# A change to a kernel

A Trainium2 kernel in Tile. Each change is traced through the code before it is run; then its result is given, and at the end why.

## The inputs

From the reference program:

~~~python
D_MODEL = 1024
BATCH = 1
SEQ = 512
DEPTH = 2
HEAD_DIM = 64
HEADS_A = 8
VDIM_A = 2 * HEAD_DIM
WIDTH_A = HEADS_A * VDIM_A
DILATED_GROUPS = ((128, 1), (512, 4), (2048, 16))
N_GROUPS_B = 3
HEADS_PER_GROUP_B = 4
HEADS_B = N_GROUPS_B * HEADS_PER_GROUP_B
WIDTH_B = HEADS_PER_GROUP_B * HEAD_DIM
D_FF = 4 * D_MODEL
ROPE_THETA = 500000.0
ROT_FRACTION = 4
Q_BLOCK = 128
EPS = 1e-6
NEG_INF = -1e30
Q_A_COLS = HEADS_A * 2 * HEAD_DIM
K_A_COLS = HEADS_A * 2 * HEAD_DIM
V_A_COLS = HEADS_A * VDIM_A
QKV_B_COLS = HEADS_B * HEAD_DIM
GATE_COLS = 2 * D_MODEL
IN_COLS = Q_A_COLS + K_A_COLS + V_A_COLS + 3 * QKV_B_COLS + GATE_COLS
IN_SPLITS = (
    Q_A_COLS,
    Q_A_COLS + K_A_COLS,
    Q_A_COLS + K_A_COLS + V_A_COLS,
    Q_A_COLS + K_A_COLS + V_A_COLS + QKV_B_COLS,
    Q_A_COLS + K_A_COLS + V_A_COLS + 2 * QKV_B_COLS,
    Q_A_COLS + K_A_COLS + V_A_COLS + 3 * QKV_B_COLS,
)
kernel_name = "hybrid_diffattn_dilated_encoder"
def setup_inputs(seed: int = 0) -> dict:
    key = jax.random.key(seed)
    ks = jax.random.split(key, 20)
    D = D_MODEL
    nrm = lambda k, shape, s: jax.random.normal(k, shape, jnp.float32) * s
    x = nrm(ks[0], (BATCH, SEQ, D), 1.0)
    c = nrm(ks[1], (BATCH, D), 1.0)
    offsets = jax.random.randint(ks[2], (BATCH, 1), 0, 1024, dtype=jnp.int32)
    positions = (jnp.arange(SEQ, dtype=jnp.int32)[None, :] + offsets).astype(jnp.int32)
    return {
        "x": x,
        "c": c,
        "positions": positions,
        "ada_w": nrm(ks[3], (DEPTH, D, 6 * D), D ** -0.5),
        "ada_b": nrm(ks[4], (DEPTH, 6 * D), 0.02),
        "norm_mix_g": 1.0 + nrm(ks[5], (DEPTH, D), 0.02),
        "norm_mlp_g": 1.0 + nrm(ks[6], (DEPTH, D), 0.02),
        "w_in": nrm(ks[7], (DEPTH, D, IN_COLS), D ** -0.5),
        "qk_gain_a": 1.0 + nrm(ks[8], (DEPTH, 2, HEAD_DIM), 0.02),
        "lambda_a": nrm(ks[9], (DEPTH, 4, HEAD_DIM), 0.1),
        "subln_g_a": 1.0 + nrm(ks[10], (DEPTH, VDIM_A), 0.02),
        "qk_gain_b": 1.0 + nrm(ks[11], (DEPTH, 2, HEAD_DIM), 0.02),
        "w_branch_a": nrm(ks[12], (DEPTH, WIDTH_A, D), WIDTH_A ** -0.5),
        "w_branch_b": nrm(ks[13], (DEPTH, WIDTH_B, D), WIDTH_B ** -0.5),
        "gate_bias": nrm(ks[14], (DEPTH, GATE_COLS), 0.02),
        "w_out": nrm(ks[15], (DEPTH, D, D), D ** -0.5),
        "w_mlp_up": nrm(ks[16], (DEPTH, D, D_FF), D ** -0.5),
        "w_mlp_down": nrm(ks[17], (DEPTH, D_FF, D), D_FF ** -0.5),
    }
def setup_inputs(seed=0):
    import zlib
    import numpy as np
    out = dict(_drawn_inputs(seed))
    spreads = {}
    factors = {'norm_mix_g': 8.0,
     'norm_mlp_g': 2.74,
     'qk_gain_a': 8.0,
     'lambda_a': 8.0,
     'subln_g_a': 8.0,
     'qk_gain_b': 8.0,
     'gate_bias': 8.0}
    for name, (base, spread) in spreads.items():
        noise = np.random.default_rng([zlib.crc32(name.encode()), seed]).standard_normal(out[name].shape)
        drawn = base * np.exp(spread * noise) if base else spread * noise
        out[name] = __import__('jax').numpy.asarray(drawn.astype(out[name].dtype))
    for name, factor in factors.items():
        out[name] = (out[name] * factor).astype(out[name].dtype)
    return out
~~~

## The kernel

This version passes the check below. Parts that the changes do not touch are left out, as marked.

~~~python
import math
from contextlib import ExitStack
import numpy as np
import concourse.bass as bass
import concourse.tile as tile
from concourse import mybir
from concourse._compat import with_exitstack
F32 = mybir.dt.float32
R32 = mybir.dt.float32r
BF = mybir.dt.bfloat16
I32 = mybir.dt.int32
AF = mybir.ActivationFunctionType
OP = mybir.AluOpType
AX = mybir.AxisListType
DEPTH = 2
D = 1024
NT = 4
KT = 8
HEADS = 8
NFF = 32
FCH = 4
EPS = 1e-6
NEG = -1e30
ROT = 16
THETA = 500000.0
NB_Q = 14
def _pi_parts():
    two_pi = 2.0 * math.pi
    c1 = round(two_pi * 2.0 ** 8) / 2.0 ** 8
    c2 = round((two_pi - c1) * 2.0 ** 19) / 2.0 ** 19
    c3 = two_pi - c1 - c2
    return c1, c2, c3
@with_exitstack
def trunk(ctx, tc, x, c, pos, ada_w, ada_b, g_mix, g_mlp, w_qkv, w_gate, gain_a, gain_b, lam_a,
          subln, w_ba, w_bb, gate_b, w_out, w_up, w_down, out):
    nc = tc.nc
    pool = lambda name, bufs=1, space=bass.MemoryType.SB: ctx.enter_context(
        tc.tile_pool(name=name, bufs=bufs, space=space))
    PS = bass.MemoryType.PSUM
    consts = pool("consts")
    smallp = pool("small", 24)
    bigp = pool("big", 26)
    rawp = pool("raw", 4)
    wp = pool("w", 5)
    halfp = pool("half", 6)
    pp = pool("p", 2)
    sp = pool("scr", 2)
    accp = pool("acc", 3, PS)
    ssp = pool("ss", 1, PS)
    tpp = pool("tp", 2, PS)
    pvp = pool("pv", 1, PS)
    dram = pool("dram", 1, bass.MemoryType.DRAM)
    def nosync(after, before):
        tc.add_manual_dep(after.ins, before.ins.name,
# ... lines 55 to 60 stand in the diff
    cbc = consts.tile([128, D], F32, name="cbc")
    nc.sync.dma_start(cbc, bass.AP(tensor=c.tensor, offset=c.offset, ap=[[0, 128], [1, D]]))
    ii = consts.tile([128, 128], F32, name="ii")
    nc.gpsimd.iota(ii, pattern=[[-1, 128]], base=0, channel_multiplier=1,
                   allow_small_or_imprecise_dtypes=True)
    ident = consts.tile([128, 128], F32, name="ident")
    nc.vector.tensor_scalar(ident, ii, 0, None, op0=OP.is_equal)
    identr = consts.tile([128, 128], R32, name="identr")
    nc.vector.tensor_copy(identr, ident)
    half_neg = consts.tile([128, 8], F32, name="half_neg")
    nc.vector.memset(half_neg, -0.5)
    xr = {}
    def load_x(t, src):
        xt = big([128, D], F32, "xt")
        nc.sync.dma_start(xt, src[t])
        return xt
    modT, nscale, nlam, sg, gb = {}, {}, {}, {}, {}
    for l in range(DEPTH):
        modT[l] = consts.tile([128, 48], F32, name=f"modT{l}")
    silu_i = [nc.scalar.activation(cbc, cbc, AF.Silu)]
    adab = {}
    for l in range(DEPTH):
        adab[l] = consts.tile([128, 48], F32, name=f"adab{l}")
        nc.sync.dma_start(adab[l], ada_b[l])
    def ada(l, j):
        raw = rawp.tile([128, D], F32, name="raw", tag="raw")
        nc.sync.dma_start(raw, ada_w[l, j])
        nc.vector.tensor_tensor_reduce(raw, raw, cbc, 1.0, adab[l][:, j:j + 1], OP.mult, OP.add,
                                       modT[l][:, j:j + 1])
    gnorm = {}
    for l in range(DEPTH):
        for m, src in ((0, g_mix), (1, g_mlp)):
            gnorm[l, m] = consts.tile([128, KT], F32, name=f"gn{l}{m}")
            nc.sync.dma_start(gnorm[l, m], src[l])
    post = consts.tile([128, NT], I32, name="post")
    nc.sync.dma_start(post, pos)
    lamt, gaint = {}, {}
    for l in range(DEPTH):
        lamt[l] = sp.tile([128, 4, 64], F32, name="lamt", tag="y")
        nc.sync.dma_start(lamt[l], bass.AP(tensor=lam_a.tensor, offset=lam_a.offset + l * 256,
                                           ap=[[0, 128], [1, 256]]))
        gaint[l] = consts.tile([128, 2, 2, 64], F32, name=f"gain{l}")
        for i, g in enumerate((gain_a, gain_b)):
            nc.sync.dma_start(gaint[l][:, i], bass.AP(tensor=g.tensor, offset=g.offset + l * 128,
                                                      ap=[[0, 128], [1, 128]]))
        sg[l] = consts.tile([128, 1], F32, name=f"sg{l}")
        nc.sync.dma_start(sg[l], subln[l])
        gb[l] = consts.tile([128, 16], F32, name=f"gb{l}")
        nc.sync.dma_start(gb[l], gate_b[l])
    lam_init = {l: 0.8 - 0.6 * math.exp(-0.3 * l) for l in range(DEPTH)}
    for l in range(DEPTH):
        d2 = small([128, 2], "d2")
        lj = sp.tile([128, 2, 64], F32, name="lj", tag="sq")
        lv = lamt[l].rearrange("p (a b) d -> p a b d", b=2)
        nc.vector.tensor_mul(lj, lv[:, :, 0], lv[:, :, 1])
        nc.vector.reduce_sum(d2, lj, axis=AX.X)
        e2 = small([128, 2], "e2")
        silu_i.append(nc.scalar.activation(e2, d2, AF.Exp))
        nlam[l] = consts.tile([128, 1], F32, name=f"nlam{l}")
        nc.vector.tensor_sub(nlam[l], e2[:, 1:2], e2[:, 0:1])
        nc.vector.tensor_scalar(nlam[l], nlam[l], -lam_init[l], None, op0=OP.add)
        nc.vector.tensor_scalar(sg[l], sg[l], 1.0 - lam_init[l], None, op0=OP.mult)
    posf = consts.tile([128, NT], F32, name="posf")
    nc.vector.tensor_copy(posf, post)
    inv_freq = (THETA ** (-np.arange(0, ROT, 2) / ROT)).astype(np.float32)
    ang = consts.tile([128, NT, 8], F32, name="ang")
    for i in range(8):
        nc.vector.tensor_scalar(ang[:, :, i], posf, float(inv_freq[i]), None, op0=OP.mult)
    magic = 1.5 * 2.0 ** 23
    kk = consts.tile([128, NT, 8], F32, name="kk")
    ka = consts.tile([128, NT, 8], F32, name="ka")
    kb = consts.tile([128, NT, 8], F32, name="kb")
    nc.vector.tensor_scalar(kk, ang, 1.0 / (2.0 * math.pi), magic, op0=OP.mult, op1=OP.add)
    nc.vector.tensor_scalar(kk, kk, -magic, None, op0=OP.add)
    nc.vector.tensor_scalar(ka, kk, 1.0 / 2048.0, magic, op0=OP.mult, op1=OP.add)
    nc.vector.tensor_scalar(ka, ka, -magic, 2048.0, op0=OP.add, op1=OP.mult)
    nc.vector.tensor_sub(kb, kk, ka)
    for cp in _pi_parts():
        for kx in (ka, kb):
            nc.vector.scalar_tensor_tensor(ang, kx, -float(cp), ang, op0=OP.mult, op1=OP.add)
    lim = 3.1415925
    nc.vector.tensor_scalar(ang, ang, lim, -lim, op0=OP.min, op1=OP.max)
    sn = consts.tile([128, NT, 8], F32, name="sn")
    cs = consts.tile([128, NT, 8], F32, name="cs")
    silu_i.append(nc.scalar.activation(sn, ang, AF.Sin))
    nc.vector.scalar_tensor_tensor(kk, ang, -1.0, ang, op0=OP.mult, op1=OP.min)
    nc.vector.tensor_scalar(kk, kk, math.pi / 2.0, None, op0=OP.add)
    silu_i.append(nc.scalar.activation(cs, kk, AF.Sin))
    nsn = consts.tile([128, NT, 8], F32, name="nsn")
    nc.vector.tensor_scalar(nsn, sn, -1.0, None, op0=OP.mult)
    GT = consts.tile([128, NT, 4, 64], F32, name="GT")
    ST = consts.tile([128, NT, 2, 4, 16], F32, name="ST")
    def tables(l):
        g = gaint[l]
        nc.gpsimd.tensor_scalar(g[:, :, 0], g[:, :, 0], 0.125, None, op0=OP.mult)
        g4 = g.rearrange("p a b d -> p (a b) d")
        nc.gpsimd.tensor_copy(GT, g4[:, None].to_broadcast([128, NT, 4, 64]))
        for hf in range(2):
            nc.gpsimd.tensor_mul(
                GT[:, :, :, 8 * hf:8 * hf + 8],
                g4[:, None, :, 8 * hf:8 * hf + 8].to_broadcast([128, NT, 4, 8]),
                cs[:, :, None].to_broadcast([128, NT, 4, 8]))
            for ab in range(2):
                for qk in range(2):
                    nc.gpsimd.tensor_mul(
                        ST[:, :, ab, 2 * qk:2 * qk + 2, 8 * hf:8 * hf + 8],
                        g[:, ab, qk, 8 - 8 * hf:16 - 8 * hf][:, None, None].to_broadcast([128, NT, 2, 8]),
                        (nsn, sn)[hf][:, :, None].to_broadcast([128, NT, 2, 8]))
    mask0 = consts.tile([128, 7, 128], BF, name="mask0")
    mask12 = consts.tile([128, 2, 128], BF, name="mask12")
    def masks():
        mf = pp.tile([128, 7, 128], F32, name="mf", tag="p")
        nc.gpsimd.iota(mf, pattern=[[-1, 7], [-4, 128]], base=3, channel_multiplier=4,
                       allow_small_or_imprecise_dtypes=True)
        nc.vector.scalar_tensor_tensor(mf, mf, -1.0, mf, op0=OP.mult, op1=OP.max)
        nc.vector.tensor_scalar(mask0, mf, 64.0, NEG, op0=OP.is_gt, op1=OP.mult)
        nc.vector.scalar_tensor_tensor(mf[:, 0], ii, -1.0, ii, op0=OP.mult, op1=OP.max)
        nc.vector.tensor_scalar(mask12[:, 0], mf[:, 0], 64.0, NEG, op0=OP.is_gt, op1=OP.mult)
        nc.vector.tensor_scalar(mf[:, 1], ii, 0.25, magic, op0=OP.mult, op1=OP.add)
        nc.vector.tensor_scalar(mf[:, 1], mf[:, 1], -magic, -4.0, op0=OP.add, op1=OP.mult)
        nc.vector.tensor_add(mf[:, 1], mf[:, 1], ii)
        nc.vector.tensor_scalar(mf[:, 1], mf[:, 1], 0.0, -1.0, op0=OP.is_equal, op1=OP.add)
        nc.vector.tensor_scalar(mask12[:, 1], mf[:, 1], -NEG, None, op0=OP.mult)
    def split_w(src, n=1024, scale=None):
        raw = rawp.tile([128, 1024], F32, name="raw", tag="raw")
        nc.sync.dma_start(raw[:, :n], src)
        hi = wp.tile([128, 1024], R32, name="wh", tag="wh")
        lo = wp.tile([128, 1024], R32, name="wl", tag="wl")
        if scale is None:
            nc.scalar.activation(hi[:, :n], raw[:, :n], AF.Copy)
            nc.vector.tensor_sub(lo[:, :n], raw[:, :n], hi[:, :n].bitcast(F32))
        else:
            nc.scalar.activation(hi[:, :n], raw[:, :n], AF.Copy, scale=scale)
            nc.vector.scalar_tensor_tensor(lo[:, :n], raw[:, :n], scale, hi[:, :n].bitcast(F32),
# ... lines 195 to 203 stand in the diff
    def norm(l, m, t, xt, aT, hT):
        n = pp.tile([128, D], F32, name="n", tag="p")
        ms = small([128, 1], "ms")
        rs = small([128, 1], "rs")
        nc.scalar.activation(n, xt, AF.Square, scale=1.0 / 32.0, accum_out=ms)
        rsq(rs, ms, 1)
        nc.scalar.activation(n, xt, AF.Copy, scale=rs)
        bT = modT[l][:, 24 * m:24 * m + 8]
# ... lines 212 to 218 stand in the diff
                cols = slice(128 * t, 128 * t + 128)
                nc.vector.tensor_scalar(h32[:, k], tp[:, k], aT[:, kt:kt + 1], bT[:, kt:kt + 1],
                                        op0=OP.mult, op1=OP.add)
                nc.scalar.activation(hT[kt][:, 0, cols], h32[:, k], AF.Copy)
                nc.vector.tensor_sub(hT[kt][:, 1, cols], h32[:, k], hT[kt][:, 0, cols].bitcast(F32))
    def affine(l, m):
        aT = small([128, KT], "aT")
        sc = modT[l][:, 24 * m + 8:24 * m + 16]
        nc.vector.scalar_tensor_tensor(aT, sc, 1.0, gnorm[l, m], op0=OP.add, op1=OP.mult)
        return aT
    def grow(l, m):
        g = pp.tile([128, D], F32, name="grow", tag="p")
        for q in range(2):
# ... lines 232 to 351 stand in the diff
                    e[:, 0:4].rearrange("p a b -> p (a b)"), s[:, 0],
                    mask0[:, 3 - t:7 - t].rearrange("p a b -> p (a b)"),
                    -1.0, 1e38, OP.add, OP.min, n1)
                nc.vector.tensor_tensor_reduce(
# ... lines 356 to 383 stand in the diff
            wh, wl, c0 = w[i]
            cw = slice(c0, c0 + 128)
            mm3(ps, wh[:, cw], wl[:, cw], srcT[kt][:, 0], srcT[kt][:, 1], i == 0, i == len(kts) - 1)
        return ps
    NRAW = 3
    for i in range(16):
        ada(0, (i % 2) * 8 + i // 2)
    tables(0)
    masks()
    for l in range(DEPTH):
        aT = affine(l, 0)
        hT = [big([128, 2, 512], R32, "hT") for _ in range(KT)]
        for t in range(NT):
            if l == 0:
                xr[t] = load_x(t, x)
            norm(l, 0, t, xr[t], aT, hT)
        if l == 0:
# ... lines 401 to 435 stand in the diff
                wb = split_w(w_bb[l, j // 4])
            psb = proj_T([(wb[0], wb[1], 256 * (j % 4) + 128 * k) for k in range(2)], range(2), obT)
            za = sp.tile([128, 512], F32, name="za", tag="f512", bufs=6)
            zb = sp.tile([128, 512], F32, name="zb", tag="f512", bufs=6)
            nc.vector.tensor_mul(za, psa, gt[:, 0])
            nc.vector.tensor_mul(zb, psb, gt[:, 1])
            nc.gpsimd.tensor_add(za, za, zb)
            z = big([128, 2, 512], R32, "zT")
            nc.scalar.activation(z[:, 0], za, AF.Copy)
            nc.vector.tensor_sub(z[:, 1], za, z[:, 0].bitcast(F32))
            zT.append(z)
        if l + 1 < DEPTH:
            tables(l + 1)
        for cc in range(2):
            w = [split_w(w_out[l, cc, i]) for i in range(4)]
            cs_ = slice(512 * cc, 512 * cc + 512)
            for t in range(NT):
                if cc == 0:
                    x1[t] = load_x(t, xsrc)
                ps = acc()
                tk = slice(128 * t, 128 * t + 128)
                for kt in range(KT):
                    wh, wl = w[kt // 2]
                    cw = slice(512 * (kt % 2), 512 * (kt % 2) + 512)
                    mm3(ps, zT[kt][:, 0, tk], zT[kt][:, 1, tk], wh[:, cw], wl[:, cw], kt == 0, kt == KT - 1)
                d = sp.tile([128, 512], F32, name="d", tag="f512", bufs=6)
                nc.vector.tensor_mul(d, ps, gm[:, cs_])
                nc.vector.tensor_add(x1[t][:, cs_], x1[t][:, cs_], d)
        aT = affine(l, 1)
        hT = [big([128, 2, 512], R32, "hF") for _ in range(KT)]
        for t in range(NT):
            norm(l, 1, t, x1[t], aT, hT)
# ... lines 468 to 470 left out
        for fc in range(NFF // FCH):
            uT = []
            for f in range(FCH):
                j = fc * FCH + f
                wh, wl = split_w(w_up[l, j])
                ps = acc()
                halves = 2 if j < 3 else 1
                for hv in range(halves):
                    wd = 512 // halves
                    hs = slice(hv * wd, hv * wd + wd)
                    for kt in range(KT):
                        kc = slice(128 * kt, 128 * kt + 128)
                        mm3(ps[:, hs], wh[:, kc], wl[:, kc], hT[kt][:, 0, hs], hT[kt][:, 1, hs],
                            kt == 0, kt == KT - 1)
                r = sp.tile([128, 512], F32, name="r", tag="f512", bufs=6)
                q = sp.tile([128, 512], F32, name="q", tag="f512", bufs=6)
                u = big([128, 2, 512], R32, "uT")
                nc.scalar.activation(r, ps, AF.Relu)
                nc.vector.scalar_tensor_tensor(q, ps, 0.0, r, op0=OP.max, op1=OP.mult)
                nc.scalar.activation(u[:, 0], q, AF.Copy)
                nc.vector.tensor_sub(u[:, 1], q, u[:, 0].bitcast(F32))
                uT.append(u)
            for cc in range(2):
                w = [split_w(w_down[l, fc, cc, i]) for i in range(2)]
                cs_ = slice(512 * cc, 512 * cc + 512)
                for t in range(NT):
                    ps = acc()
                    tk = slice(128 * t, 128 * t + 128)
                    for f in range(FCH):
                        wh, wl = w[f // 2]
                        cw = slice(512 * (f % 2), 512 * (f % 2) + 512)
                        mm3(ps, uT[f][:, 0, tk], uT[f][:, 1, tk], wh[:, cw], wl[:, cw], f == 0, f == FCH - 1)
                    d = sp.tile([128, 512], F32, name="d", tag="f512", bufs=6)
                    nc.vector.tensor_mul(d, ps, gf[:, cs_])
                    last = fc == NFF // FCH - 1
                    (nc.vector if last else nc.gpsimd).tensor_add(x1[t][:, cs_], x1[t][:, cs_], d)
                    if last and l == DEPTH - 1:
                        nc.sync.dma_start(out[t, :, cs_], x1[t][:, cs_])
            if l + 1 < DEPTH:
                for i in range(6):
                    ada(l + 1, fc * 6 + i)
        if l + 1 < DEPTH:
            for t in range(NT):
                nc.sync.dma_start(x2d[t], x1[t])
                xr[t] = x1[t]
_ORDER = ["x", "c", "pos", "ada_w", "ada_b", "g_mix", "g_mlp", "w_qkv", "w_gate", "gain_a", "gain_b",
          "lam_a", "subln", "w_ba", "w_bb", "gate_b", "w_out", "w_up", "w_down"]
def _layout(i):
    C = np.ascontiguousarray
    a = {}
    a["x"] = C(np.asarray(i["x"])[0].reshape(128, NT, D).transpose(1, 0, 2))
    a["c"] = C(i["c"])
    a["pos"] = C(np.asarray(i["positions"])[0].reshape(128, NT))
    a["ada_w"] = C(np.asarray(i["ada_w"]).transpose(0, 2, 1)).reshape(DEPTH, 48, 128, D)
    a["ada_b"] = C(np.asarray(i["ada_b"]).reshape(DEPTH, 48, 128).transpose(0, 2, 1))
    a["g_mix"] = C(np.asarray(i["norm_mix_g"]).reshape(DEPTH, KT, 128).transpose(0, 2, 1))
    a["g_mlp"] = C(np.asarray(i["norm_mlp_g"]).reshape(DEPTH, KT, 128).transpose(0, 2, 1))
    w = np.asarray(i["w_in"]).reshape(DEPTH, 4, 2, 128, -1)
    starts = [[o + 128 * h for o in (0, 1024, 2048)] for h in range(HEADS)]
    for hf in range(2):
        for g in range(3):
            starts.append([o + 256 * g + 128 * hf for o in (3072, 3840, 4608)])
    pieces = []
    for st in starts:
        pc = np.concatenate([w[..., s:s + 128] for s in st], axis=-1)
        pieces.append(pc.transpose(0, 1, 3, 2, 4).reshape(DEPTH, 4, 128, 768))
    a["w_qkv"] = C(np.stack(pieces, axis=1))
    def stationary(m):
        dd, k, n = m.shape
        return C(m.reshape(dd, k // 128, 128, n // 128, 128).transpose(0, 3, 2, 1, 4)).reshape(
            dd, n // 128, 128, k)
    def moving(m):
        dd, k, n = m.shape
        return C(m.reshape(dd, k // 256, 2, 128, n // 512, 512).transpose(0, 4, 1, 3, 2, 5)).reshape(
            dd, n // 512, k // 256, 128, 1024)
    a["w_gate"] = stationary(np.asarray(i["w_in"])[:, :, 5376:])
    a["w_ba"] = stationary(np.asarray(i["w_branch_a"]))
    a["w_bb"] = C(stationary(np.asarray(i["w_branch_b"])).reshape(DEPTH, 2, 4, 128, 256)
                  .transpose(0, 1, 3, 2, 4)).reshape(DEPTH, 2, 128, 1024)
    a["w_out"] = moving(np.asarray(i["w_out"]))
    a["w_up"] = stationary(np.asarray(i["w_mlp_up"]))
    wd = moving(np.asarray(i["w_mlp_down"]))
    nf = NFF // FCH
    a["w_down"] = C(wd.reshape(DEPTH, 2, nf, FCH // 2, 128, 1024).transpose(0, 2, 1, 3, 4, 5))
    a["gain_a"] = C(i["qk_gain_a"])
    a["gain_b"] = C(i["qk_gain_b"])
# ... lines 557 to 560 left out
def kernel(**inputs):
# ... lines 562 to 566 left out
    for name in _ORDER:
        arrays[f"in_{name}"] = a[name]
        args.append(nc.dram_tensor(f"in_{name}", a[name].shape, mybir.dt.from_np(a[name].dtype),
                                   kind="ExternalInput").ap())
    args.append(nc.dram_tensor("out_x", (NT, 128, D), F32, kind="ExternalOutput").ap())
# ... lines 572 to 576 left out
~~~

## The check

Each version is built for the chip and then run in the instruction-level simulator with its race detector on. The run must end, and the outputs must be finite and agree with the reference within bounds. A version can fail by a data race, a semaphore race, a deadlock, NaN or inf, wrong values, a read of memory that it has not written, or a refusal by the build. The simulator fills memory that was never written with NaN and refuses most reads of bytes that still belong to an earlier tile. Tile gives a tile its slot at its first write; tiles of one tag take their slots in the order in which the code first writes them, while other ready work may be reordered; a deadlock over slots is found when the kernel is built.

## Change 1, to the kernel above

~~~diff
--- before.py
+++ after.py
@@ -55,6 +55,14 @@
                           mybir.DependencyInfo(mybir.DependencyClass.NoSync,
                                                mybir.DependencyReason.DATA), reason="order")
     small = lambda shape, name: smallp.tile(shape, F32, name=name, tag="s")
+    chain = {"on": False, "last": None}
+    def pe(ins):
+        if chain["on"] and chain["last"] is not None:
+            nosync(ins, chain["last"])
+        chain["last"] = ins
+        return ins
+    matmul = lambda *a, **k: pe(nc.tensor.matmul(*a, **k))
+    transpose = lambda *a: pe(nc.tensor.transpose(*a))
     big = lambda shape, dt, name: bigp.tile(shape, dt, name=name, tag="big")
     acc = lambda: accp.tile([128, 512], F32, name="acc", tag="acc")
     tps = lambda: tpp.tile([128, 4, 128], F32, name="tp", tag="tp")
@@ -195,9 +203,9 @@
                                            op0=OP.mult, op1=OP.subtract)
         return hi, lo
     def mm3(o, sh, sl, mh, ml, start, stop):
-        nc.tensor.matmul(o, sh, mh, start=start, stop=False)
-        nc.tensor.matmul(o, sh, ml, start=False, stop=False)
-        nc.tensor.matmul(o, sl, mh, start=False, stop=stop)
+        matmul(o, sh, mh, start=start, stop=False)
+        matmul(o, sh, ml, start=False, stop=False)
+        matmul(o, sl, mh, start=False, stop=stop)
     def rsq(o, a, n):
         nc.gpsimd.tensor_scalar(a, a, EPS, None, op0=OP.add)
         nc.gpsimd.tensor_tensor(o, a, half_neg[:, :n], op=OP.pow)
@@ -212,7 +220,7 @@
         for q in range(2):
             tp = tps()
             for k in range(4):
-                nc.tensor.transpose(tp[:, k], n[:, (4 * q + k) * 128:(4 * q + k + 1) * 128], ident)
+                transpose(tp[:, k], n[:, (4 * q + k) * 128:(4 * q + k + 1) * 128], ident)
             h32 = sp.tile([128, 4, 128], F32, name="h32", tag="f512", bufs=6)
             for k in range(4):
                 kt = 4 * q + k
@@ -232,120 +240,153 @@
             tp = tps()
             for k in range(4):
                 j = 24 * m + 16 + 4 * q + k
-                nc.tensor.transpose(tp[:, k], modT[l][:, j:j + 1].to_broadcast([128, 128]), ident)
+                transpose(tp[:, k], modT[l][:, j:j + 1].to_broadcast([128, 128]), ident)
             nc.scalar.activation(g[:, 512 * q:512 * q + 512], tp.rearrange("p a b -> p (a b)"), AF.Copy)
         return g
     def qkv(l, p, ab, hT):
-        w = [split_w(w_qkv[l, p, i], 768) for i in range(4)]
-        q2 = big([128, 2, 512], R32, "q2")
-        k2 = big([128, 2, 512], R32, "k2")
-        kl = halfp.tile([128, 512], R32, name="kl", tag="half")
-        v = halfp.tile([128, NT, 128], F32, name="v", tag="half")
-        for t in range(NT):
-            ps = acc()
+        w, kv = [], []
+        def load():
+            w.extend(split_w(w_qkv[l, p, i], 768) for i in range(4))
+        def begin():
+            kv.extend([big([128, 2, 512], R32, "q2"), big([128, 2, 512], R32, "k2"),
+                       halfp.tile([128, 512], R32, name="kl", tag="half"),
+                       halfp.tile([128, NT, 128], F32, name="v", tag="half")])
+        def slot(t):
+            st = {}
             tk = slice(128 * t, 128 * t + 128)
-            for kt in range(KT):
-                wh, wl = w[kt // 2]
-                cw = slice(384 * (kt % 2), 384 * (kt % 2) + 384)
-                mm3(ps[:, :384], hT[kt][:, 0, tk], hT[kt][:, 1, tk], wh[:, cw], wl[:, cw],
-                    kt == 0, kt == KT - 1)
-            ps4 = ps[:, :256].rearrange("p (a d) -> p a d", d=64)
-            sq = sp.tile([128, 4, 64], F32, name="sq", tag="sq")
-            nc.scalar.activation(sq, ps4, AF.Square, scale=0.125)
-            ms = small([128, 4], "ms4")
-            rs = small([128, 4], "rs4")
-            nc.vector.reduce_sum(ms, sq, axis=AX.X)
-            rsq(rs, ms, 4)
-            y = sp.tile([128, 4, 64], F32, name="y", tag="y")
-            g = GT[:, t, 2 * ab:2 * ab + 2][:, :, None].to_broadcast([128, 2, 2, 64])
-            nc.vector.tensor_mul(y.rearrange("p (a b) d -> p a b d", b=2),
-                                 ps4.rearrange("p (a b) d -> p a b d", b=2), g)
-            sw = sp.tile([128, 4, 2, 8], F32, name="sw")
-            nc.vector.tensor_mul(sw, ps4[:, :, :16].rearrange("p a (h d) -> p a h d", h=2)[:, :, ::-1],
-                                 ST[:, t, ab].rearrange("p a (h d) -> p a h d", h=2))
-            nc.scalar.activation(v[:, t], ps[:, 256:384], AF.Copy)
-            nc.gpsimd.tensor_add(y[:, :, :16], y[:, :, :16], sw.rearrange("p a h d -> p a (h d)"))
-            nc.vector.tensor_mul(y, y, rs[:, :, None].to_broadcast([128, 4, 64]))
-            T = sp.tile([128, 10, 64], R32, name="T", tag="T")
-            nc.scalar.activation(T[:, 0:4:3], y[:, 0:2], AF.Copy)
-            nc.scalar.activation(T[:, 4:8].rearrange("p (a b) d -> p a b d", b=2),
-                                 y[:, 2:4, None].to_broadcast([128, 2, 2, 64]), AF.Copy)
-            nc.vector.tensor_sub(T[:, 1:3], y[:, 0:2], T[:, 0:4:3].bitcast(F32))
-            nc.vector.tensor_sub(T[:, 8:10], y[:, 2:4], T[:, 4:8:2].bitcast(F32))
-            Tb = T.rearrange("p a d -> p (a d)")
-            tp = tps()
-            for i in range(4):
-                nc.tensor.transpose(tp[:, i].bitcast(R32), Tb[:, 128 * i:128 * i + 128], identr)
-            nc.scalar.activation(q2[:, :, tk], tp[:, 0:2], AF.Copy)
-            nc.scalar.activation(k2[:, :, tk], tp[:, 2:4], AF.Copy)
-            tp = tps()
-            nc.tensor.transpose(tp[:, 0].bitcast(R32), Tb[:, 512:640], identr)
-            nc.vector.tensor_copy(kl[:, tk], tp[:, 0])
-        return q2, k2, kl, v
+            def part(k0, k1):
+                if k0 == 0:
+                    if t == 0:
+                        begin()
+                    st["ps"] = acc()
+                for kt in range(k0, k1):
+                    wh, wl = w[kt // 2]
+                    cw = slice(384 * (kt % 2), 384 * (kt % 2) + 384)
+                    mm3(st["ps"][:, :384], hT[kt][:, 0, tk], hT[kt][:, 1, tk], wh[:, cw], wl[:, cw],
+                        kt == 0, kt == KT - 1)
+                if k1 == KT:
+                    st["T"] = after(st["ps"])
+            def after(ps):
+                v = kv[3]
+                ps4 = ps[:, :256].rearrange("p (a d) -> p a d", d=64)
+                sq = sp.tile([128, 4, 64], F32, name="sq", tag="sq")
+                nc.scalar.activation(sq, ps4, AF.Square, scale=0.125)
+                ms = small([128, 4], "ms4")
+                rs = small([128, 4], "rs4")
+                nc.vector.reduce_sum(ms, sq, axis=AX.X)
+                rsq(rs, ms, 4)
+                y = sp.tile([128, 4, 64], F32, name="y", tag="y")
+                g = GT[:, t, 2 * ab:2 * ab + 2][:, :, None].to_broadcast([128, 2, 2, 64])
+                nc.vector.tensor_mul(y.rearrange("p (a b) d -> p a b d", b=2),
+                                     ps4.rearrange("p (a b) d -> p a b d", b=2), g)
+                sw = sp.tile([128, 4, 2, 8], F32, name="sw")
+                nc.vector.tensor_mul(sw, ps4[:, :, :16].rearrange("p a (h d) -> p a h d", h=2)[:, :, ::-1],
+                                     ST[:, t, ab].rearrange("p a (h d) -> p a h d", h=2))
+                nc.scalar.activation(v[:, t], ps[:, 256:384], AF.Copy)
+                nc.gpsimd.tensor_add(y[:, :, :16], y[:, :, :16], sw.rearrange("p a h d -> p a (h d)"))
+                nc.vector.tensor_mul(y, y, rs[:, :, None].to_broadcast([128, 4, 64]))
+                T = sp.tile([128, 10, 64], R32, name="T", tag="T")
+                nc.scalar.activation(T[:, 0:4:3], y[:, 0:2], AF.Copy)
+                nc.scalar.activation(T[:, 4:8].rearrange("p (a b) d -> p a b d", b=2),
+                                     y[:, 2:4, None].to_broadcast([128, 2, 2, 64]), AF.Copy)
+                nc.vector.tensor_sub(T[:, 1:3], y[:, 0:2], T[:, 0:4:3].bitcast(F32))
+                nc.vector.tensor_sub(T[:, 8:10], y[:, 2:4], T[:, 4:8:2].bitcast(F32))
+                return T.rearrange("p a d -> p (a d)")
+            def turn():
+                q2, k2, kl, _ = kv
+                tp = tps()
+                for i in range(4):
+                    transpose(tp[:, i].bitcast(R32), st["T"][:, 128 * i:128 * i + 128], identr)
+                nc.scalar.activation(q2[:, :, tk], tp[:, 0:2], AF.Copy)
+                nc.scalar.activation(k2[:, :, tk], tp[:, 2:4], AF.Copy)
+                tp = tps()
+                transpose(tp[:, 0].bitcast(R32), st["T"][:, 512:640], identr)
+                nc.vector.tensor_copy(kl[:, tk], tp[:, 0])
+            return {"parts": [lambda: part(0, 3), lambda: part(3, 6), lambda: part(6, 8)], "turn": turn}
+        return {"kv": kv, "load": load, "slots": [slot(t) for t in range(NT)]}
     last_exp = [None]
     def scores(o, c, qt, kv, ks):
         q2, k2, kl, _ = kv
-        nc.tensor.matmul(o, q2[:, c, qt], k2[:, c, ks], start=True, stop=False)
+        matmul(o, q2[:, c, qt], k2[:, c, ks], start=True, stop=False)
         r = slice(64 * c, 64 * c + 64)
-        nc.tensor.matmul(o, q2[r, c, qt], kl[r, ks], start=False, stop=True)
+        matmul(o, q2[r, c, qt], kl[r, ks], start=False, stop=True)
     def to_T(src, dst):
         tp = tps()
         for t in range(NT):
-            nc.tensor.transpose(tp[:, t], src[:, t], ident)
+            transpose(tp[:, t], src[:, t], ident)
         tpf = tp.rearrange("p a b -> p (a b)")
         nc.scalar.activation(dst[:, 0], tpf, AF.Copy)
         nc.vector.tensor_sub(dst[:, 1], tpf, dst[:, 0].bitcast(F32))
     def att_a(l, kv, oaT):
-        v = kv[3]
-        pv = pvp.tile([128, NT, 128], F32, name="pv", tag="pv")
-        r0 = small([128, NT], "r0")
-        so = small([128, NT], "so")
-        for t in range(NT):
+        st = {}
+        def begin():
+            st["pv"] = pvp.tile([128, NT, 128], F32, name="pv", tag="pv")
+            st["r0"] = small([128, NT], "r0")
+        def tile_(t):
+            u = {}
             qt = slice(128 * t, 128 * t + 128)
-            s = ssp.tile([128, 2, 512], F32, name="s", tag="s")
-            for cc in range(2):
-                scores(s[:, cc], cc, qt, kv, slice(0, 512))
-            nm = small([128, 2], "nm")
-            nc.vector.reduce_max(nm, s, axis=AX.X, negate=True)
-            p = pp.tile([128, 2, 512], F32, name="p", tag="p")
-            sm = small([128, 2], "sm")
-            for cc in range(2):
-                last_exp[0] = nc.scalar.activation(p[:, cc], s[:, cc], AF.Exp, bias=nm[:, cc:cc + 1],
-                                                   accum_out=sm[:, cc:cc + 1])
-            r2 = small([128, 2], "r2")
-            nc.vector.reciprocal(r2, sm)
-            rho = small([128, 1], "rho")
-            nc.vector.scalar_tensor_tensor(rho, sm[:, 0:1], nlam[l], r2[:, 1:2], op0=OP.mult, op1=OP.mult)
-            nc.gpsimd.tensor_copy(r0[:, t:t + 1], r2[:, 0:1])
-            nc.vector.scalar_tensor_tensor(p[:, 0], p[:, 1], rho, p[:, 0], op0=OP.mult, op1=OP.add)
-            tp = tps()
-            for k in range(4):
-                nc.tensor.transpose(tp[:, k], p[:, 0, 128 * k:128 * k + 128], ident)
-            wT = sp.tile([128, 4, 128], F32, name="wT", tag="f512", bufs=6)
-            nc.scalar.activation(wT, tp, AF.Copy)
-            for k in range(4):
-                nc.tensor.matmul(pv[:, t], wT[:, k], v[:, k], start=k == 0, stop=k == 3)
-        o = sp.tile([128, NT, 128], F32, name="o", tag="f512", bufs=6)
-        for t in range(NT):
-            nc.scalar.activation(o[:, t], pv[:, t], AF.Square, scale=r0[:, t:t + 1],
-                                 accum_out=so[:, t:t + 1])
-        nc.gpsimd.tensor_scalar(so, so, 1.0 / 128.0, EPS, op0=OP.mult, op1=OP.add)
-        f = small([128, NT], "f")
-        nc.gpsimd.tensor_tensor(f, so, half_neg[:, :NT], op=OP.pow)
-        nc.gpsimd.tensor_mul(f, f, r0)
-        nc.vector.tensor_mul(o, pv, f[:, :, None].to_broadcast([128, NT, 128]))
-        to_T(o, oaT)
+            def score():
+                s = ssp.tile([128, 2, 512], F32, name="s", tag="s")
+                for cc in range(2):
+                    scores(s[:, cc], cc, qt, kv, slice(0, 512))
+                nm = small([128, 2], "nm")
+                nc.vector.reduce_max(nm, s, axis=AX.X, negate=True)
+                p = u["p"] = pp.tile([128, 2, 512], F32, name="p", tag="p")
+                sm = small([128, 2], "sm")
+                for cc in range(2):
+                    last_exp[0] = nc.scalar.activation(p[:, cc], s[:, cc], AF.Exp, bias=nm[:, cc:cc + 1],
+                                                       accum_out=sm[:, cc:cc + 1])
+                r2 = small([128, 2], "r2")
+                nc.vector.reciprocal(r2, sm)
+                rho = small([128, 1], "rho")
+                nc.vector.scalar_tensor_tensor(rho, sm[:, 0:1], nlam[l], r2[:, 1:2], op0=OP.mult,
+                                               op1=OP.mult)
+                if t == 0:
+                    begin()
+                nc.gpsimd.tensor_copy(st["r0"][:, t:t + 1], r2[:, 0:1])
+                nc.vector.scalar_tensor_tensor(p[:, 0], p[:, 1], rho, p[:, 0], op0=OP.mult, op1=OP.add)
+            def turn():
+                tp = tps()
+                for k in range(4):
+                    transpose(tp[:, k], u["p"][:, 0, 128 * k:128 * k + 128], ident)
+                u["wT"] = sp.tile([128, 4, 128], F32, name="wT", tag="f512", bufs=6)
+                nc.scalar.activation(u["wT"], tp, AF.Copy)
+            def value():
+                for k in range(4):
+                    matmul(st["pv"][:, t], u["wT"][:, k], kv[3][:, k], start=k == 0, stop=k == 3)
+                if t == NT - 1:
+                    after()
+            return [score, turn, value] + ([lambda: to_T(st["o"], oaT)] if t == NT - 1 else [])
+        def after():
+            pv, r0 = st["pv"], st["r0"]
+            so = small([128, NT], "so")
+            o = st["o"] = sp.tile([128, NT, 128], F32, name="o", tag="f512", bufs=6)
+            for t in range(NT):
+                nc.scalar.activation(o[:, t], pv[:, t], AF.Square, scale=r0[:, t:t + 1],
+                                     accum_out=so[:, t:t + 1])
+            nc.gpsimd.tensor_scalar(so, so, 1.0 / 128.0, EPS, op0=OP.mult, op1=OP.add)
+            f = small([128, NT], "f")
+            nc.gpsimd.tensor_tensor(f, so, half_neg[:, :NT], op=OP.pow)
+            nc.gpsimd.tensor_mul(f, f, r0)
+            nc.vector.tensor_mul(o, pv, f[:, :, None].to_broadcast([128, NT, 128]))
+        return [tile_(t) for t in range(NT)]
     def att_b(kvs, obT):
-        pv = pvp.tile([128, NT, 2, 64], F32, name="pvb", tag="pv")
-        sall = small([128, NT, 2], "sall")
-        for t in range(NT):
+        st = {}
+        def begin():
+            st["pv"] = pvp.tile([128, NT, 2, 64], F32, name="pvb", tag="pv")
+            st["sum"] = small([128, NT, 2], "sall")
+        def tile_(t, hd):
+            u = {}
             qt = slice(128 * t, 128 * t + 128)
-            for hd in range(2):
+            hc = slice(64 * hd, 64 * hd + 64)
+            def score():
+                if t == 0 and hd == 0:
+                    begin()
                 s = ssp.tile([128, 2, 512], F32, name="s", tag="s")
                 scores(s[:, 0], hd, qt, kvs[0], slice(0, 512))
                 for g in (1, 2):
                     scores(s[:, 1, 128 * g - 128:128 * g], hd, qt, kvs[g], qt)
-                e = pp.tile([128, 6, 128], F32, name="e", tag="p")
+                e = u["e"] = pp.tile([128, 6, 128], F32, name="e", tag="p")
                 n1 = small([128, 1], "n1")
                 n2 = small([128, 1], "n2")
                 nc.vector.tensor_tensor_reduce(
@@ -356,28 +397,33 @@
                     e[:, 4:6].rearrange("p a b -> p (a b)"), s[:, 1, 0:256],
                     mask12.rearrange("p a b -> p (a b)"), -1.0, n1, OP.add, OP.min, n2)
                 last_exp[0] = nc.scalar.activation(e, e, AF.Exp, bias=n2, scale=-1.0,
-                                                   accum_out=sall[:, t, hd:hd + 1])
-                wT = []
+                                                   accum_out=st["sum"][:, t, hd:hd + 1])
+            def turn():
+                u["wT"] = []
                 for a, n in ((0, 4), (4, 2)):
                     tp = tps()
                     for k in range(n):
-                        nc.tensor.transpose(tp[:, k], e[:, a + k], ident)
+                        transpose(tp[:, k], u["e"][:, a + k], ident)
                     wt = sp.tile([128, 4, 128], F32, name="wT", tag="f512", bufs=6)
                     nc.scalar.activation(wt[:, :n], tp[:, :n], AF.Copy)
-                    wT.append(wt)
-                hc = slice(64 * hd, 64 * hd + 64)
+                    u["wT"].append(wt)
+            def value():
+                pv = st["pv"]
                 for k in range(4):
-                    nc.tensor.matmul(pv[:, t, hd], wT[0][:, k], kvs[0][3][:, k, hc],
-                                     start=k == 0, stop=False)
+                    matmul(pv[:, t, hd], u["wT"][0][:, k], kvs[0][3][:, k, hc], start=k == 0, stop=False)
                 for g in (1, 2):
-                    nc.tensor.matmul(pv[:, t, hd], wT[1][:, g - 1], kvs[g][3][:, t, hc],
-                                     start=False, stop=g == 2)
-        rb = small([128, NT, 2], "rb")
-        nc.vector.reciprocal(rb, sall)
-        o = sp.tile([128, NT, 128], F32, name="ob", tag="f512", bufs=6)
-        nc.vector.tensor_mul(o.rearrange("p t (a d) -> p t a d", a=2), pv,
-                             rb[:, :, :, None].to_broadcast([128, NT, 2, 64]))
-        to_T(o, obT)
+                    matmul(pv[:, t, hd], u["wT"][1][:, g - 1], kvs[g][3][:, t, hc],
+                           start=False, stop=g == 2)
+                if t == NT - 1 and hd == 1:
+                    after()
+            return [score, turn, value] + ([lambda: to_T(st["o"], obT)] if t == NT - 1 and hd == 1 else [])
+        def after():
+            rb = small([128, NT, 2], "rb")
+            nc.vector.reciprocal(rb, st["sum"])
+            o = st["o"] = sp.tile([128, NT, 128], F32, name="ob", tag="f512", bufs=6)
+            nc.vector.tensor_mul(o.rearrange("p t (a d) -> p t a d", a=2), st["pv"],
+                                 rb[:, :, :, None].to_broadcast([128, NT, 2, 64]))
+        return [tile_(t, hd) for t in range(NT) for hd in range(2)]
     def proj_T(w, kts, srcT, o=None):
         ps = acc() if o is None else o
         for i, kt in enumerate(kts):
@@ -401,35 +447,89 @@
             xsrc = x
         else:
             xsrc = x2d
-        oaT = []
+        oaT = [big([128, 2, 512], R32, "oaT") for _ in range(HEADS)]
+        obT = [big([128, 2, 512], R32, "obT") for _ in range(2)]
+        pieces = [qkv(l, p, int(p >= HEADS), hT) for p in range(NB_Q)]
+        gates = {}
+        def gate_slot(j, i):
+            st = {}
+            def part(k0, k1):
+                if k0 == 0:
+                    if i == 0:
+                        gates[j] = big([128, 2, 512], F32, "gate")
+                    st["w"] = split_w(w_gate[l, 8 * i + j])
+                    st["ps"] = acc()
+                wh, wl = st["w"]
+                for kt in range(k0, k1):
+                    cw = slice(128 * kt, 128 * kt + 128)
+                    mm3(st["ps"], wh[:, cw], wl[:, cw], hT[kt][:, 0], hT[kt][:, 1], kt == 0, kt == KT - 1)
+                if k1 == KT:
+                    src = st["ps"]
+                    if j < NRAW:
+                        nc.scalar.activation(gates[j][:, i], src, AF.Copy)
+                        src = gates[j][:, i]
+                    st["src"] = src
+                    if j >= NRAW:
+                        sigmoid()
+            def sigmoid():
+                ins = nc.scalar.activation(gates[j][:, i], st["src"], AF.Sigmoid,
+                                           bias=gb[l][:, 8 * i + j:8 * i + j + 1])
+                nosync(ins, last_exp[0])
+            return {"parts": [lambda: part(0, 3), lambda: part(3, 6), lambda: part(6, 8)],
+                    "sigmoid": sigmoid}
+        slots = []
+        for p in range(NB_Q):
+            slots += pieces[p]["slots"]
+        gslots = [gate_slot(j, i) for j in range(NRAW) for i in range(2)]
+        slots += gslots
+        due = {}
+        tiles = []
         for h in range(HEADS):
-            kv = qkv(l, h, 0, hT)
-            oaT.append(big([128, 2, 512], R32, "oaT"))
-            att_a(l, kv, oaT[h])
-            if l == 0:
-                for i in range(4):
-                    ada(0, 16 + 4 * h + i)
-        obT = []
+            for k, tl in enumerate(att_a(l, pieces[h]["kv"], oaT[h])):
+                tiles.append((4 * h + 5 + k, tl))
         for hf in range(2):
-            kvs = [qkv(l, 8 + 3 * hf + g, 1, hT) for g in range(3)]
-            obT.append(big([128, 2, 512], R32, "obT"))
-            att_b(kvs, obT[hf])
+            kvs = [pieces[8 + 3 * hf + g]["kv"] for g in range(3)]
+            for k, tl in enumerate(att_b(kvs, obT[hf])):
+                tiles.append((45 + 12 * hf + k, tl))
+        first = 0
+        for at, tl in tiles:
+            first = max(first, at)
+            for d, stage in enumerate(tl):
+                due.setdefault(first + (0, 1, 1, 2)[d], {}).setdefault(("score", "turn", "value", "out")[d],
+                                                                     []).append(stage)
+            first += 1
+        chain["on"] = True
+        pieces[0]["load"]()
+        for k in range(max(len(slots), max(due) + 1)):
+            do = due.get(k, {})
+            run = lambda name: [f() for f in do.get(name, [])]
+            parts = slots[k]["parts"] if k < len(slots) else [lambda: None] * 3
+            if k % 4 == 3 and k // 4 + 1 < NB_Q:
+                pieces[k // 4 + 1]["load"]()
+            parts[0]()
+            run("turn")
+            run("score")
+            parts[1]()
+            run("value")
+            if 0 < k <= 4 * NB_Q:
+                slots[k - 1]["turn"]()
+            run("out")
+            parts[2]()
+            if l == 0 and k < 32:
+                ada(0, 16 + k)
+        chain["on"] = False
+        for g in gslots:
+            g["sigmoid"]()
         gm = grow(l, 0)
         x1 = {}
         zT = []
         wb = None
         for j in range(KT):
-            gt = big([128, 2, 512], F32, "gate")
-            for i in range(2):
-                wh, wl = split_w(w_gate[l, 8 * i + j])
-                ps = proj_T([(wh, wl, 128 * k) for k in range(KT)], range(KT), hT)
-                if j < NRAW:
-                    nc.scalar.activation(gt[:, i], ps, AF.Copy)
-                    src = gt[:, i]
-                else:
-                    src = ps
-                ins = nc.scalar.activation(gt[:, i], src, AF.Sigmoid, bias=gb[l][:, 8 * i + j:8 * i + j + 1])
-                nosync(ins, last_exp[0])
+            if j >= NRAW:
+                for i in range(2):
+                    for f in gate_slot(j, i)["parts"]:
+                        f()
+            gt = gates[j]
             wh, wl = split_w(w_ba[l, j], scale=sg[l])
             psa = proj_T([(wh, wl, 128 * k) for k in range(KT)], range(KT), oaT)
             if j % 4 == 0:
~~~

### Trace

1. Hunks, in order.
- Hunk 1 adds `chain`, `pe`, `matmul` and `transpose`. Each TensorE instruction gets a NoSync edge to the previous one while `chain["on"]` is true.
- Hunks 2 and 3 route `mm3` and the norm transposes through the wrappers.
- Hunk 4 routes `grow`'s transposes the same way. It splits `qkv` into `load`, `slots` with three parts, and `turn` (tags acc, tp, sq, y, T, big, half, s). It splits `att_a` and `att_b` into score, turn and value stages (tags s in PSUM, pv, p, f512).
- Hunk 5 finishes `att_b` (`turn`, `value`, `after`).
- Hunk 6 replaces the per-head loop with a slot schedule `due`, moves the gates for j < 3 into it, and moves the layer-0 `ada` calls to one per slot.
- No hunk alters a pool's buffer count.

2. Chain semantics. `nosync(ins, chain["last"])` makes the new instruction follow the last one, the same use as `nosync(ins, last_exp[0])`. While it is on, all TensorE work keeps the order in which the code writes it. Any TensorE instruction held for a slot therefore holds every later one, scores included. The order of the code is legal only if no TensorE instruction is held for a slot that cannot come free before a later one has run.

3. The schedule in numbers. Piece p has slots 4p..4p+3. Each slot's `turn` runs one k later. For A heads, `tiles.append((4 * h + 5 + k, tl))` gives head 0 scores at k = 5..8 and head 7 scores at k = 33..36, with values up to k = 37 and the out stage at k = 38. For B, `45 + 12 * hf + k` gives half 0 scores at k = 45..52 and values at 46..53. Half 1 scores run at 57..64, values at 58..65, out at 66. `first = max(first, at)` moves none of these. There are 56 + 6 = 62 slots and the loop runs to 67.

4. Do reads follow writes? Head 0 scores at k = 5 need `q2`, `k2` and `kl` of slots 0..3. Slot 3's turn runs at k = 4, so they exist. Half 0 needs pieces 8..10, and slot 43's turn runs at k = 44, before k = 45. `kv` is the same list that `begin` extends at run time, and `load` fills `w` at k = 4p − 1 before part 0. `st["pv"]` and `st["r0"]` are created by `begin` in the first score. Names close.

5. Big tag, 26 slots. Is it exceeded? At k = 48: hT 8, oaT 8 (the last is written at k = 38), pieces 8..10 six, piece 11 two, which is 24. `obT[0]` is not written until k = 54, so a tile created early takes no slot yet. Piece 12's first turn at k = 49 makes 26. Piece 13's first turn is at k = 53, after half 0's last score at k = 52, which ends the reads of six `q2`/`k2` tiles. The count fits at that point.

6. Weights tags `wh`/`wl`, 5 slots each. Piece p + 1's four loads come at k = 4p + 3, before that slot's parts finish with the last tiles of piece p. These are ACT and VectorE writes, and the remaining reads of piece p's weights by slot 4p + 3 do not wait for piece p + 1's weights. In the code order, the gate weights come one at a time. No cycle shows here.

7. Half tag: `halfp = pool("half", 6)`, with `kl` and `v` per piece. Is six enough now that piece 11 overlaps half 0's attention?
- A phase: at k = 4h + 8, piece h + 2 writes its `v` while heads h and h + 1 are still live: at most two tiles each for h and h + 1, then `v` of h + 2, five at most; `kl` of h + 2 follows at k = 4h + 9. `kl` of h is last read at k = 4h + 8 and `v` of h at k = 4h + 9. Piece h + 3 begins at k = 4h + 12. This fits.
- B phase: piece 8 writes `v` at k = 32 and `kl` at k = 33; piece 9 at 36 and 37; piece 10 at 40 and 41. Head 7's tiles are done after k = 37. From k = 41 the six slots hold `v` and `kl` of pieces 8, 9 and 10.
- Piece 11 is slots 44..47. At k = 44, `after` issues `nc.scalar.activation(v[:, t], ps[:, 256:384], AF.Copy)` with t = 0: the first write of a seventh tile.

8. When is one of the six freed? `kl` of all three pieces is read by `scores(s[:, 0], hd, qt, kvs[0], ...)` and by the loop over g, in every tile up to t = 3, hd = 1, at k = 52. `v` of piece 8 is read in `kvs[0][3][:, k, hc]` in every value stage to k = 53, and `v` of pieces 9 and 10 at `[:, t, hc]` also to k = 53. So the earliest release needs the score of k = 52 to have run.

9. Can TensorE reach k = 52 with that write pending? The `v` copy of slot 44 is the last reader that keeps its `ps`, so that acc slot stays held. Slots 45 and 46 write the same unplaced `v` tile, so their acc slots stay held too. `accp` has 3 slots. Slot 47's `part(0, 3)` calls `acc()`, and its first matmul has no slot. By the chain, the scores of k = 47 come after that matmul, and so do all scores to k = 52.

10. The transposes reach the same point earlier or together. Slot 44's turn at k = 45 ends with `nc.vector.tensor_copy(kl[:, tk], tp[:, 0])`, and `kl` of piece 11 also needs a half slot, so one of the 2 `tp` slots is held. Slot 45's turn at k = 46 holds the second. The first transpose at k = 47 then has no slot, with scores of k = 47..52 behind it in the chain. Either resource alone closes the cycle.

11. Could reordering escape it? Tiles of one tag take slots in code order, and the chain fixes TensorE. The seventh half tile waits for k = 52; k = 52 waits for k = 47; k = 47 waits for an acc or tp slot; that waits for the seventh tile. No schedule breaks this. In the passing version, `kvs` of half 1 were built after `att_b(kvs, obT[hf])` of half 0, so six tiles were enough.

12. Remaining places. PSUM: acc 3 banks, `s` two, tp 2, pv 1 make 8, unchanged. `gates` tiles are written by ACT from k = 56 and reach `zT` through `gates[j]`. The `ada` calls at k < 32 give columns 16..47, as 4 per head over 8 heads did. Sigmoids for j < 3 run after the loop with `last_exp[0]` set. None fails before k = 47.

13. Weighing. The slot cycle over the half tag is certain on every schedule and met in layer 0, and a deadlock over slots is found at the build. Nothing else comes earlier. The forecast is a deadlock.

Verdict before the run: it deadlocks (chance of passing: 4 in 100).

### Result

The version deadlocked.

~~~text
DeadlockException: Deadlock detected!
Tile wh_4537 (needed by I-4539, InstActivation from kernel.py::198) is waiting for a slot of tag 'wh' (without tag= or offset=, a tile's tag is its name) of pool 'w' (bufs=5); all of that tag's slots are held by wh_4241, wh_4247, wh_4253, wh_4259, wh_4531.
Tile raw_4903 (needed by I-4904, InstDMACopy from kernel.py::194) is waiting for a slot of tag 'raw' (without tag= or offset=, a tile's tag is its name) of pool 'raw' (bufs=4); all of that tag's slots are held by raw_4535, raw_4541, raw_4547, raw_4897.
Tile v_4320 (needed by I-4367, InstActivation from kernel.py::285) is waiting for a slot of tag 'half' of pool 'half' (bufs=6); all of that tag's slots are held by kl_3398, kl_3774, kl_4075, v_3399, v_3775, v_4076.
Tile acc_4553 (needed by I-4554, InstMatmult from kernel.py::64) is waiting for a slot of tag 'acc' (without tag= or offset=, a tile's tag is its name) of pool 'acc' (bufs=3); all of that tag's slots are held by acc_4321, acc_4375, acc_4444.
If the tiles on a line above must be live at the same time, raise bufs= for their tag or give some of them another tag.
  line 672, in kernel: with tile.TileContext(nc) as tc:
~~~

## Trying a fix

Steps 7 to 11 found it: `v_4320` is piece 11's `v`, the six `half` slots hold three `kl` and three `v`, and `acc_4553` waits behind `acc_4321`, `acc_4375` and `acc_4444`. Pieces 12 and 13 would need tiles too, so pieces 11 to 13 must start after half 0's scores.

~~~diff
--- before.py
+++ after.py
@@ -479,8 +479,11 @@
                     "sigmoid": sigmoid}
         slots = []
+        starts = {}
+        gslots = [gate_slot(j, i) for j in range(NRAW) for i in range(2)]
         for p in range(NB_Q):
+            if p == HEADS + 3:
+                slots += gslots + [{"parts": [lambda: None] * 3}] * 2
+            starts[len(slots)] = p
             slots += pieces[p]["slots"]
-        gslots = [gate_slot(j, i) for j in range(NRAW) for i in range(2)]
-        slots += gslots
         due = {}
         tiles = []
@@ -491,5 +494,5 @@
             kvs = [pieces[8 + 3 * hf + g]["kv"] for g in range(3)]
             for k, tl in enumerate(att_b(kvs, obT[hf])):
-                tiles.append((45 + 12 * hf + k, tl))
+                tiles.append((45 + 20 * hf + k, tl))
         first = 0
         for at, tl in tiles:
@@ -505,6 +508,6 @@
             run = lambda name: [f() for f in do.get(name, [])]
             parts = slots[k]["parts"] if k < len(slots) else [lambda: None] * 3
-            if k % 4 == 3 and k // 4 + 1 < NB_Q:
-                pieces[k // 4 + 1]["load"]()
+            if k + 1 in starts:
+                pieces[starts[k + 1]]["load"]()
             parts[0]()
             run("turn")
@@ -512,5 +515,5 @@
             parts[1]()
             run("value")
-            if 0 < k <= 4 * NB_Q:
+            if 0 < k <= len(slots) and "turn" in slots[k - 1]:
                 slots[k - 1]["turn"]()
             run("out")
~~~

Gates fill slots 44 to 49, two slots idle, and piece 11 starts at 52. Its `v` is written after half 0's last score frees three `kl` tiles, and its `kl` at k = 53 after the last value stage. Half 1 scores from k = 65, after piece 13's turn at 64. The new risk is the `big` tag: three gates, `hT`, `oaT`, `obT[0]` and three pieces make exactly 26. `obT[1]` comes at k = 74, after those reads. No pool grows. Chance of passing: 85 in 100.

The patched version passed the check.

The run confirms that moving the slots removes the cycle, and that `big` suffices at 26; it was the simulator's check, with no run on a chip. "must start after half 0's scores" is too strong: piece 11 starts at k = 52 beside the last score, and raising `bufs` for the tag was another way, given space. The patch gives up half 0's overlap with pieces 11 to 13 except at k = 52 to 54, where its last score, value and out stages run beside piece 11, and half 1's with the gates, which now run beside half 0.

## Why change 1 failed

The rule that decides is in the message: a tile waits until a slot of its tag is free. With `chain` on, that wait is part of a cycle, since `chain` holds every later TensorE instruction behind the first one that has no slot, and so holds the scores and values whose reads would free the `half` slots.

The kernel before the change built the second half's `kvs` after `att_b` of the first, so the three pieces of one half were the most that `halfp` had to hold there. The waiting `wh` and `raw` tiles follow from the stop.

On a chip. The build stops while the instructions are being ordered, so no program exists and nothing reaches a chip.

The trace in hindsight. The forecast was right, by the right cause; steps 7 to 9 and 11 decided it.

Step 10 is false in "The transposes reach the same point earlier or together": at k = 47 `parts[0]()` comes before `run("turn")`, so the acc matmul is met first in the chain, and the message lists no `tp` tile.

In step 3, 67 is the bound of `range`; the last k is 66. The message names no layer; that the stop comes in layer 0 follows from the code, since both layers run the same schedule and layer 0 comes first. No deciding step rested on a left-out line. The patched version leaves `pool("half", 6)` as it was and passed, which bears out that the schedule was at fault.

To carry over. When a change interleaves producers with consumers, above all where it also pins TensorE order, count each tag's live tiles at every slot of the schedule, and follow what the first tile without a slot keeps held, here the acc tiles that block the scores which would free it.
